# A change to a kernel

A Trainium2 kernel in raw Bass. Each change is traced through the code before it is run; then its result is given, and at the end why.

## The inputs

From the reference program:

~~~python
D_MODEL = 1024
BATCH = 1
SEQ = 512
DEPTH = 1
DEC_BATCH = 1
DEC_SEQ = 1024
PAST_LEN = 128
GRID_W = 64
N_Q_HEADS = 8
N_KV_HEADS = 2
GQA_GROUP = N_Q_HEADS // N_KV_HEADS
HEAD_DIM = 64
ATTN_WIDTH = N_Q_HEADS * HEAD_DIM
KV_WIDTH = N_KV_HEADS * HEAD_DIM
ROPE_THETA = 10000.0
Q_BLOCK = 128
M_HEADS = 4
M_HEAD_DIM = 128
M_WIDTH = M_HEADS * M_HEAD_DIM
M_CHUNK = 64
N_GATE_PRE = 4 * M_HEADS
D_FF = 2816
CONV_W = 3
EPS = 1e-6
IN_SIZES = (ATTN_WIDTH, KV_WIDTH, KV_WIDTH,
            M_WIDTH, M_WIDTH, M_WIDTH, M_WIDTH,
            N_GATE_PRE,
            D_MODEL, D_MODEL)
D_IN = ATTN_WIDTH + 2 * KV_WIDTH + 4 * M_WIDTH + N_GATE_PRE + 2 * D_MODEL
kernel_name = "hybrid_axial_gqa_mlstm_convffn_encoder"
_drawn_inputs = setup_inputs
def setup_inputs(seed: int = 0) -> dict:
    key = jax.random.key(seed)
    ks = jax.random.split(key, 24)
    f32 = jnp.float32
    def w(k, shape, fan_in):
        return jax.random.normal(k, shape, f32) * (fan_in ** -0.5)
    def gain(k, shape):
        return 1.0 + 0.05 * jax.random.normal(k, shape, f32)
    kb = jax.random.split(ks[17], 4)
    fbias = jnp.linspace(3.0, 6.0, M_HEADS, dtype=f32)
    b_if = jnp.concatenate([
        0.1 * jax.random.normal(kb[0], (M_HEADS,), f32),
        fbias + 0.1 * jax.random.normal(kb[1], (M_HEADS,), f32),
        0.1 * jax.random.normal(kb[2], (M_HEADS,), f32),
        fbias + 0.1 * jax.random.normal(kb[3], (M_HEADS,), f32)])
    b_if = jnp.tile(b_if[None], (DEPTH, 1))
    return {
        "x_prompt": jax.random.normal(ks[0], (BATCH, SEQ, D_MODEL), f32),
        "x_sample": jax.random.normal(ks[1], (DEC_BATCH, DEC_SEQ, D_MODEL), f32),
        "norm_mix_pre": gain(ks[2], (DEPTH, D_MODEL)),
        "w_in": w(ks[3], (DEPTH, D_MODEL, D_IN), D_MODEL),
        "b_if": b_if,
        "q_norm": gain(ks[4], (DEPTH, HEAD_DIM)),
        "k_norm": gain(ks[5], (DEPTH, HEAD_DIM)),
        "mlstm_norm": gain(ks[6], (DEPTH, M_WIDTH)),
        "w_attn_o": w(ks[7], (DEPTH, ATTN_WIDTH, D_MODEL), ATTN_WIDTH),
        "w_mlstm_o": w(ks[8], (DEPTH, M_WIDTH, D_MODEL), M_WIDTH),
        "w_out": w(ks[9], (DEPTH, D_MODEL, D_MODEL), D_MODEL),
        "norm_mix_post": gain(ks[10], (DEPTH, D_MODEL)),
        "norm_ffn_pre": gain(ks[11], (DEPTH, D_MODEL)),
        "w_up": w(ks[12], (DEPTH, D_MODEL, 2 * D_FF), D_MODEL),
        "conv_w": w(ks[13], (DEPTH, CONV_W, D_FF), CONV_W),
        "conv_b": 0.01 * jax.random.normal(ks[14], (DEPTH, D_FF), f32),
        "w_down": w(ks[15], (DEPTH, D_FF, D_MODEL), D_FF),
        "norm_ffn_post": gain(ks[16], (DEPTH, D_MODEL)),
    }
def setup_inputs(seed=0):
    import zlib
    import numpy as np
    out = dict(_drawn_inputs(seed))
    spreads = {}
    factors = {'q_norm': 8.0, 'k_norm': 8.0, 'conv_b': 8.0, 'mlstm_norm': 2.683}
    for name, (base, spread) in spreads.items():
        noise = np.random.default_rng([zlib.crc32(name.encode()), seed]).standard_normal(out[name].shape)
        drawn = base * np.exp(spread * noise) if base else spread * noise
        out[name] = __import__('jax').numpy.asarray(drawn.astype(out[name].dtype))
    for name, factor in factors.items():
        out[name] = (out[name] * factor).astype(out[name].dtype)
    return out
~~~

## The kernel

This version passes the check below. Parts that the changes do not touch are left out, as marked.

~~~python
# ... lines 1 to 4 stand in the diff
F32R = mybir.dt.float32r
ACT = mybir.ActivationFunctionType
ALU = mybir.AluOpType
AX_X = mybir.AxisListType.X
P = 128
D = 1024
KD = D // P
SEG_TILES = (4, 8)
NT = sum(SEG_TILES)
TOK = NT * P
CH = 512
NCH = TOK // CH
GRID_W = 64
HEAD = 64
NQ, NKV = 8, 2
# ... lines 20 to 22 left out
MH, MD = 4, 128
MW = MH * MD
# ... lines 25 to 35 left out
SEG_OF_CHUNK = [(0, 4), (4, 12), (4, 12)]
# ... lines 37 to 42 left out
def mm3(pe, out, w_hi, w_lo, x_hi, x_lo, first, last, **kw):
    pe.matmul(out, w_hi, x_hi, start=first, stop=False, **kw)
    pe.matmul(out, w_lo, x_hi, start=False, stop=False, **kw)
    return pe.matmul(out, w_hi, x_lo, start=False, stop=last, **kw)
def norm_and_qkv(nc, k):
    with ExitStack() as ctx:
        def sb(name, shape, dt=F32):
            return ctx.enter_context(nc.sbuf_tensor(name, shape, dt))
        used = []
        def sem(name):
            used.append(ctx.enter_context(nc.semaphore(name)))
            return used[-1]
        fill = k.fill
        WQ = QKV + N_GATE
        wq_hi = sb("wqkv_hi", [P, KD, WQ], F32R)
        wq_lo = sb("wqkv_lo", [P, KD, WQ], F32R)
        raw = sb("wqkv_raw", [P, 4, WQ])
# ... lines 60 to 69 left out
        v_hi, v_lo = sb("v_st_hi", [P, 2, NKV * HEAD], F32R), sb("v_st_lo", [P, 2, NKV * HEAD], F32R)
# ... lines 71 to 75 left out
        qkT_hi, qkT_lo = (sb(f"qkT_{s}", [P, 2, QK // P, P], F32R) for s in ("hi", "lo"))
# ... lines 77 to 93 left out
        v_copied, v_split, gates_placed = sem("v_copied"), sem("v_split_a"), sem("gates_placed")
# ... lines 95 to 102 left out
        def cols(t):
            return slice(t * P, (t + 1) * P)
# ... lines 105 to 109 left out
        def _(sp):
# ... lines 111 to 115 left out
            def load_w(kt):
                if kt >= 4:
                    sp.wait_ge(w_split, kt - 3)
                sp.dma_start(raw[:, kt % 4, 0:QKV], wv[kt, :, 0:QKV]).then_inc(w_in[kt % 4], 16)
                sp.dma_start(raw[:, kt % 4, QKV:WQ], wv[kt, :, COL_GATE:COL_GATE + N_GATE]).then_inc(w_in[kt % 4], 16)
# ... lines 121 to 124 left out
            def store_v(t):
                sp.wait_ge(v_split, t + 1)
                sp.dma_start(k.v_hi[cols(t), :], v_hi[:, t % 2, :].bitcast(F32)).then_inc(v_out[t % 2], 16)
                sp.dma_start(k.v_lo[cols(t), :], v_lo[:, t % 2, :].bitcast(F32)).then_inc(v_out[t % 2], 16)
# ... lines 129 to 161 left out
            for done in (h_out, v_out, qkT_out):
                for b in range(2):
                    sp.wait_ge(done[b], 32 * (NT // 2))
        @block.scalar
        def _(act):
            def statistics(t):
# ... lines 168 to 174 left out
                act.activation(stat[:, 2 + b:3 + b], stat[:, b:b + 1], ACT.Sqrt, scale=1.0 / D,
                               bias=k.eps[:, 0:1]).then_inc(rooted, 1)
# ... lines 177 to 182 left out
            def qk_stats(t):
# ... lines 184 to 200 left out
                act.activation(qstat[:, 1, :], qstat[:, 0, :], ACT.Sqrt, scale=1.0 / HEAD,
                               bias=k.eps[:, 0:1]).then_inc(qk_rooted, 1)
# ... lines 203 to 240 left out
        def _(dve):
# ... lines 242 to 245 left out
            def scale(t):
# ... lines 247 to 314 left out
        def _(pool):
# ... lines 316 to 339 left out
        def _(pe):
# ... lines 341 to 391 left out
class Projection:
    RAW, OUT, SLOTS, PASS = 2, 4, 10, 16
    def __init__(self, nc, ctx, k):
        def sb(name, shape, dt=F32):
            return ctx.enter_context(nc.sbuf_tensor(name, shape, dt))
        def sem(name):
            return ctx.enter_context(nc.semaphore(name))
        self.k, self.slots, self.pZ, self.begun, self.asked = k, self.SLOTS, None, 0, self.KEPT
        self.groups = 2 * NCH * self.PASS
        self.raw = sb("win_raw", [P, 2, KD, P])
        self.w_hi, self.w_lo = sb("win_hi", [P, 2, KD, P], F32R), sb("win_lo", [P, 2, KD, P], F32R)
# ... lines 403 to 406 left out
        self.hi_done, self.split = sem("win_hi_done"), sem("win_split")
        self.product, self.kept, self.h_free = sem("z_product"), sem("z_kept"), sem("hT_free")
    KEPT = KD
    def ends(self, start, units):
        out, done = [], start
# ... lines 412 to 421 left out
    def load_w(self, sp, g):
        if g >= self.groups:
            return
        _, tile = self.place(g)
# ... lines 426 to 472 left out
    def unit(self, pe, x):
# ... lines 474 to 483 left out
        done = mm3(pe, self.pZ[:, b, :], self.w_hi[:, b, kt, :], self.w_lo[:, b, kt, :],
# ... lines 485 to 493 left out
def attention(nc, k):
    with ExitStack() as ctx:
        def sb(name, shape, dt=F32):
            return ctx.enter_context(nc.sbuf_tensor(name, shape, dt))
        used = []
        def sem(name):
            used.append(ctx.enter_context(nc.semaphore(name)))
            return used[-1]
        H2 = HEAD
        fill = k.fill
        fill.pZ = ctx.enter_context(nc.psum_tensor("pZ_a", [P, 2, CH], F32))
        UNITS = [(g, c, NQ // NKV * g + j) for g in range(NKV) for c in range(NCH) for j in range(NQ // NKV)]
        KT = [SEG_OF_CHUNK[c][1] - SEG_OF_CHUNK[c][0] for _, c, _ in UNITS]
        STEPS = [(u, s) for u in range(len(UNITS)) for s in range(KT[u] // 2)]
        NU, NS = len(UNITS), len(STEPS)
        FIRST = [STEPS.index((u, 0)) for u in range(NU)] + [NS]
# ... lines 510 to 524 left out
        ones = sb("att_ones", [P, 2], F32R)
# ... lines 526 to 528 left out
        s_f, s_hi, s_lo = sb("p_fold", [P, CH]), sb("p_fold_hi", [P, CH], F32R), sb("p_fold_lo", [P, CH], F32R)
# ... lines 530 to 532 left out
        R = 64
        bias_i, bias_f = sb("bias_i", [R, 1]), sb("bias_f", [R, 1])
        gi, gf, t0, t1 = (sb(f"gate_{n}", [R, TOK]) for n in ("gi", "gf", "t0", "t1"))
# ... lines 536 to 547 left out
        added_up, weighed = sem("p_added"), sem("weighed")
# ... lines 549 to 555 left out
        def keys(u, step):
            first = SEG_OF_CHUNK[UNITS[u][1]][0] + 2 * step
# ... lines 558 to 585 left out
        def _(sp):
# ... lines 587 to 659 left out
        def _(pool):
# ... lines 661 to 674 left out
        def _(act):
# ... lines 676 to 735 left out
        def _(dve):
# ... lines 737 to 773 left out
            def invert(u):
# ... lines 775 to 779 left out
                dve.tensor_tensor(rwide[:, :, :], wide_ones, rinv[:, :].unsqueeze(2).to_broadcast([P, 4, P]),
                                  ALU.mult).then_inc(widened, 1)
            def normalise(u):
# ... lines 783 to 786 left out
                dve.tensor_tensor(o_out[:, u % 2, :], o_sum[:, u % 2, :], pD[0:H2, :], ALU.mult).then_inc(normed, 1)
            def scan(out_t, data1, op1, n):
                s0, s1 = ((0, SEG_TILES[0] * P), (SEG_TILES[0] * P, TOK))[n // 2]
                if n % 2 == 0:
                    dve.tensor_tensor_scan(out_t[0:32, s0:s1], g_ones[0:32, 0:s1 - s0], data1[0:32, s0:s1], 0.0,
                                           ALU.mult, op1).then_inc(g_dve, 1)
                else:
                    rev = slice(s1 - 1, s0 - 1 if s0 else None, -1)
                    dve.tensor_tensor_scan(out_t[32:64, rev], g_ones[32:64, 0:s1 - s0], data1[32:64, rev], 0.0,
                                           ALU.mult, op1).then_inc(g_dve, 1)
            def gate_scans(n):
                if n == 0:
                    dve.wait_ge(g_act, 5)
                    dve.scalar_tensor_tensor(out=gf[:, :], in0=gf[:, :], scalar=0.0, in1=t0[:, :],
                                             op0=ALU.min, op1=ALU.subtract).then_inc(g_dve, 1)
# ... lines 802 to 804 left out
                elif n == 5:
                    dve.wait_ge(g_dve, 5)
                    dve.tensor_tensor(gi[:, :], gi[:, :], t1[:, :], ALU.subtract).then_inc(g_dve, 1)
# ... lines 808 to 810 left out
                elif n == 10:
                    dve.wait_ge(g_dve, 10)
                    dve.tensor_scalar(gf[:, :], t0[:, :], -1.0, None, ALU.mult).then_inc(g_dve, 1)
                elif n == 11:
                    dve.wait_ge(g_dve, 11)
                    dve.tensor_tensor(t0[:, :], gf[:, :], t1[:, :], ALU.subtract).then_inc(g_dve, 1)
# ... lines 817 to 854 left out
        def _(pe):
# ... lines 856 to 875 left out
            def scores(i):
                u, step = STEPS[i]
                if step == 0:
                    pe.wait_ge(m_kept, u + 1)
                for a, kt in enumerate(keys(u, step)):
                    cols, j = slice(kt * P, (kt + 1) * P), 2 * i + a
                    if j >= 2:
                        pe.wait_ge(exped, j - 1)
                    pe.matmul(pS[:, j % 2, :], k_st[:, cols], q_st[:, u % 3, :], start=True, stop=False)
                    pe.matmul(pS[:, j % 2, :], k_m[0:H2 + 1, cols], q_m[0:H2 + 1, u % 3, :],
                              start=False, stop=True).then_inc(scored, 1)
            def weigh(i):
                u, step = STEPS[i]
# ... lines 889 to 894 left out
                for a, kt in enumerate(keys(u, step)):
                    cols = slice(a * CH, (a + 1) * CH)
# ... lines 897 to 899 left out
                last.then_inc(weighed, 1)
            def sums(u):
# ... lines 902 to 904 left out
                for qb in range(4):
                    cols = slice(qb * P, (qb + 1) * P)
                    pe.matmul(pD[:, 2 * qb:2 * qb + 2], s_hi[:, cols], ones[:, :], start=True, stop=False)
                    last = pe.matmul(pD[:, 2 * qb:2 * qb + 2], s_lo[:, cols], ones[:, :], start=False, stop=True)
                last.then_inc(summed, 1)
            def turn_inverse(u):
                pe.wait_ge(widened, u + 1)
                for qb in range(4):
                    last = pe.transpose(pD[:, qb * P:(qb + 1) * P], rwide[:, qb, :], k.ident[:, :])
                last.then_inc(r_turned, 1)
            def turn_gates(src, banks):
                for bank, n0, n1 in halves:
                    for t in range(n0, n1):
                        last = pe.transpose(banks[bank][:, (t - n0) * R:(t - n0 + 1) * R], src[:, t * P:(t + 1) * P],
                                            k.ident[0:R, 0:R])
# ... lines 920 to 922 left out
            for i in slots():
# ... lines 924 to 930 left out
                if i + 2 >= 0 and i + 2 < NS:
                    scores(i + 2)
# ... lines 933 to 943 left out
            sums(NU - 1)
            project(LAST_PART[1])
            turn_inverse(NU - 1)
            project(LAST_PART[2])
            pe.wait_ge(exped, 2 * NS)
            pe.wait_ge(g_dve, 12)
# ... lines 950 to 955 stand in the diff
            return ctx.enter_context(nc.sbuf_tensor(name, shape, dt))
        used = []
        def sem(name):
            used.append(ctx.enter_context(nc.semaphore(name)))
            return used[-1]
        fill = k.fill
        fill.pZ = ctx.enter_context(nc.psum_tensor("pZ_m", [P, 2, CH], F32))
        RING, MRING = 3, 4
        raw = sb("m_raw", [P, 2, 3, CH])
        negA = sb("negA_rows", [P, 2, TOK])
        negA_m = sb("negA_masked", [P, MRING, P])
        q_hi, q_lo = sb("mq_hi", [P, TOK], F32R), sb("mq_lo", [P, TOK], F32R)
        k_hi, k_lo = sb("mk_hi", [P, TOK], F32R), sb("mk_lo", [P, TOK], F32R)
        v_hi, v_lo = sb("mv_hi", [P, NT, MD], F32R), sb("mv_lo", [P, NT, MD], F32R)
        ones = sb("m_ones", [P, 2], F32R)
        w_all = sb("w_all", [P, RING, CH])
        w_hi, w_lo = sb("mw_hi", [P, RING, CH], F32R), sb("mw_lo", [P, RING, CH], F32R)
        w_sum = sb("w_sum", [P, 2, 2, CH])
        s_hi, s_lo = sb("w_sum_hi", [P, 2, CH], F32R), sb("w_sum_lo", [P, 2, CH], F32R)
        num = sb("h_num", [P, 2, CH])
# ... lines 976 to 981 stand in the diff
        pV = ctx.enter_context(nc.psum_tensor("pMV", [P, 2, 4, MD], F32))
        fixed, masked = sem("m_fixed"), sem("masked")
        raw_in, neg_in = [sem(f"m_raw_in{b}") for b in range(2)], [sem(f"neg_in{c}") for c in range(NCH)]
        hi_qk, split, a_ready = sem("m_hi"), sem("m_split"), sem("a_ready")
        v_turned, v_hi_done, v_split = sem("v_turned"), sem("v_hi_done"), sem("v_split")
        scored, decayed, multiplied = sem("m_scored"), sem("decayed"), sem("multiplied")
        hi_done, lo_done, weighed = sem("w_hi_done"), sem("w_lo_done"), sem("m_weighed")
        cleared, added_up = sem("w_sum_cleared"), sem("w_sum_added")
# ... lines 990 to 1015 stand in the diff
        def cut(c):
# ... lines 1017 to 1023 stand in the diff
            return last_of(j - 1) + 1 if j else 0
        def after(x, lag):
            return [j for j in range(NCH * MH) if last_of(j) + lag == x]
        def made_ready(x):
            n, m = divmod(x, NI)
            if m in PREPARE:
# ... lines 1030 to 1035 stand in the diff
            def load_qkv(j):
                n, c = divmod(j, NCH)
# ... lines 1038 to 1043 stand in the diff
                n, c = divmod(j, NCH)
# ... lines 1045 to 1050 stand in the diff
            load_qkv(0)
            load_neg(0)
            load_qkv(1)
            load_neg(1)
            load_neg(2)
            load_qkv(2)
            fill.load_ready(sp, START)
            for x in range(len(ITEMS)):
# ... lines 1059 to 1067 left out
                fill.load_ready(sp, START + sum(DUE[:x]))
            for g in ENDS[-1]:
                fill.store(sp, g)
            fill.wait_stores(sp, fill.groups)
        @block.gpsimd
        def _(pool):
            pool.memset(ones[:, :].bitcast(F32), 1.0).then_inc(fixed, 1)
# ... lines 1075 to 1083 stand in the diff
                pool.tensor_tensor(negA_m[:, y % MRING, :], negA[:, d, t0:t0 + P], k.mask[:, d, :],
# ... lines 1085 to 1093 stand in the diff
                    pool.memset(w_sum[:, j % 2, :, :], 0.0).then_inc(cleared, 1)
                    pool.wait_ge(cleared, j + 1)
# ... lines 1096 to 1101 stand in the diff
            for x in range(len(ITEMS)):
                while asked < len(DIAG) and DIAG[asked] <= x + 2:
                    mask(asked)
                    asked += 1
                add_up(x)
            pool.wait_ge(fixed, 1)
        @block.scalar
        def _(act):
            def prepare(j):
                n, c = divmod(j, NCH)
                b = j % 2
                act.wait_ge(raw_in[b], 48 * (j // 2 + 1))
                if n:
                    act.wait_ge(weighed, NI * (n - 1) + (LAST[0] + 1 if c == 0 else NI))
                act.activation(k_hi[:, cut(c)], raw[:, b, 1, :], ACT.Copy, scale=MD ** -0.5).then_inc(hi_qk, 1)
# ... lines 1117 to 1131 stand in the diff
                    y = DIAG.index(x)
                    act.wait_ge(masked, y + 1)
                    last = act.activation(w_all[:, x % RING, diag * P:(diag + 1) * P], negA_m[:, y % MRING, :],
                                          ACT.Exp, bias=bias)
                for lo, hi in ((b0, b1),) if diag is None else ((b0, diag), (diag + 1, b1)):
                    if lo < hi:
                        last = act.activation(w_all[:, x % RING, lo * P:hi * P],
# ... lines 1139 to 1149 stand in the diff
                if j:
                    act.wait_ge(h_turned, j)
                act.activation(num[:, 0, :], pN[:, 0, :], ACT.Copy).then_inc(copied_f, 1)
            prepare(0)
            decays(0)
            for x in range(len(ITEMS)):
                if x + 1 < len(ITEMS):
                    decays(x + 1)
# ... lines 1158 to 1163 stand in the diff
                    fill.keep(act, g)
                    fill.high(act, g + 2)
            for g in ENDS[-1]:
                fill.keep(act, g)
            keep_num(NCH * MH - 1)
        @block.vector
        def _(dve):
            def prepare(j):
                n, c = divmod(j, NCH)
                b = j % 2
                if n:
                    dve.wait_ge(decayed, NI * (n - 1) + (LAST[0] + 1 if c == 0 else NI))
                tiles = slice(4 * c, 4 * c + 4)
                dve.tensor_scalar(a_head[:, :, tiles], k.a_col[:, :, tiles, n], 1.0, None, ALU.mult).then_inc(a_ready, 1)
                dve.wait_ge(hi_qk, 2 * (j + 1))
                dve.scalar_tensor_tensor(out=k_lo[:, cut(c)], in0=raw[:, b, 1, :], scalar=MD ** -0.5,
                                         in1=k_hi[:, cut(c)].bitcast(F32), op0=ALU.mult,
                                         op1=ALU.subtract).then_inc(split, 1)
                dve.tensor_tensor(q_lo[:, cut(c)], raw[:, b, 0, :], q_hi[:, cut(c)].bitcast(F32),
                                  ALU.subtract).then_inc(split, 1)
# ... lines 1184 to 1200 stand in the diff
            def split_sums(j):
# ... lines 1202 to 1207 stand in the diff
                                  ALU.subtract).then_inc(sum_split, 1)
                dve.wait_ge(weighed, last_of(j) + 1)
                if j:
                    dve.wait_ge(h_turned, j)
                dve.tensor_copy(num[:, 1, :], pN[:, 1, :]).then_inc(copied_b, 1)
            def denominators(j):
                n, c = divmod(j, NCH)
                den = floor_c[:, 3, :, :]
                dve.wait_ge(den_done, j + 1)
                dve.tensor_copy(den.rearrange("p d b -> p (d b)"),
                                pV[:, 1, 0, 0:16].rearrange("p (x e) -> p x e", e=2)[:, :, 0]).then_inc(den_read, 1)
                dve.wait_ge(den_read, j + 1)
                dve.scalar_tensor_tensor(out=floor_c[:, 0, :, :], in0=den, scalar=-1.0, in1=den,
                                         op0=ALU.mult, op1=ALU.max).then_inc(steps, 1)
                dve.wait_ge(steps, 3 * j + 1)
                dve.tensor_tensor(floor_c[:, 1, :, :], floor_c[:, 0, :, :], k.floor[:, :, 4 * c:4 * c + 4, n],
                                  ALU.max).then_inc(steps, 1)
                dve.wait_ge(steps, 3 * j + 2)
                dve.reciprocal(floor_c[:, 2, :, :], floor_c[:, 1, :, :]).then_inc(steps, 1)
            def divide(j):
                n, c = divmod(j, NCH)
                dve.wait_ge(steps, 3 * j + 3)
# ... lines 1230 to 1235 stand in the diff
                                      ALU.mult).then_inc(scaled, 1)
                dve.wait_ge(scaled, 2 * j + 2)
                dve.tensor_tensor(k.h_sum[:, 4 * c:4 * c + 4, n, :], part[:, 0, :, :], part[:, 1, :, :],
                                  ALU.add).then_inc(added, 1)
            prepare(0)
            multiply(0)
            for x in range(len(ITEMS) + TAIL):
                if x + 1 < len(ITEMS):
# ... lines 1244 to 1254 stand in the diff
                for j in after(x, SUMS):
                    split_sums(j)
                for j in after(x, DENOMINATOR):
                    denominators(j)
            dve.wait_ge(added, NCH * MH)
        @block.tensor
        def _(pe):
            def project(n):
                fill.run(pe, n)
            def prepare(j):
                n, c = divmod(j, NCH)
                b = j % 2
                pe.wait_ge(raw_in[b], 48 * (j // 2 + 1))
                if j:
                    pe.wait_ge(v_split, j)
                divided = sum(1 for y in range(NCH * MH) if last_of(y) + TURN <= ready_at[j])
                if divided:
                    pe.wait_ge(scaled, 2 * divided)
# ... lines 1273 to 1302 stand in the diff
                    pe.wait_ge(scaled, 2 * j)
                for d in range(2):
                    for b in range(4):
                        out = pV[:, 1, 0, 2 * (4 * d + b):2 * (4 * d + b) + 2]
                        cols = slice(b * P, (b + 1) * P)
                        pe.matmul(out, s_hi[:, d, cols], ones[:, :], start=True, stop=False)
                        last = pe.matmul(out, s_lo[:, d, cols], ones[:, :], start=False, stop=True)
                last.then_inc(den_done, 1)
            def turn_back(j, readied):
                pe.wait_ge(copied_f, j + 1)
                pe.wait_ge(copied_b, j + 1)
                pe.wait_ge(den_read, j + 1)
                pe.wait_ge(v_split, readied)
                for d in range(2):
                    for b in range(4):
                        last = pe.transpose(pV[:, d, b, :], num[:, d, b * P:(b + 1) * P], k.ident[:, :])
                last.then_inc(h_turned, 1)
            ready_at = {0: -1}
            for x in range(len(ITEMS)):
# ... lines 1322 to 1327 left out
            scores(0)
            scores(1)
            for x in range(len(ITEMS) + TAIL):
                for j in after(x, TURN):
                    turn_back(j, sum(1 for r in ready_at.values() if r < x))
                if x < len(ITEMS):
                    for j in made_ready(x):
                        prepare(j)
# ... lines 1336 to 1348 stand in the diff
        def sb(name, shape, dt=F32):
            return ctx.enter_context(nc.sbuf_tensor(name, shape, dt))
        def sem(name):
            return ctx.enter_context(nc.semaphore(name))
        gain = sb("m_gain", [P, MH])
        sq = sb("m_sq", [P, 2, NT, MD])
        hn = sb("m_hn", [P, 2, NT, MD])
# ... lines 1356 to 1367 left out
        def _(sp):
            for h in range(MH):
                sp.dma_start(gain[:, h:h + 1], k.mlstm_norm[h * MD:(h + 1) * MD].rearrange("(p a) -> p a", a=1))\
# ... lines 1371 to 1378 left out
        def _(act):
            def m_hi(h):
                act.wait_ge(gated, h + 1)
                act.activation(k.b_hi[:, MH + h, :], mT_st[:, h % 2, :], ACT.Copy).then_inc(m_hi_done, 1)
# ... lines 1383 to 1386 left out
            for h in range(MH):
# ... lines 1388 to 1390 left out
                act.activation(stat[:, h % 2, 1, :], stat[:, h % 2, 0, :], ACT.Sqrt, scale=1.0 / MD,
                               bias=k.eps[:, 0:1]).then_inc(rooted, 1)
# ... lines 1393 to 1395 left out
                act.activation(k.b_hi[:, h, :], k.a_T[:, h, :], ACT.Copy).then_inc(a_hi_done, 1)
# ... lines 1397 to 1400 left out
        def _(pool):
            k.ffn.begin(pool)
            for a in range(MW // P):
                pool.wait_ge(a_hi_done, a + 1)
                pool.tensor_tensor(k.b_lo[:, a, :], k.a_T[:, a, :], k.b_hi[:, a, :].bitcast(F32),
                                   ALU.subtract).then_inc(a_split, 1)
            pool.wait_ge(a_split, MW // P)
        @block.vector
        def _(dve):
            def sums(h):
# ... lines 1411 to 1413 left out
                dve.tensor_reduce(stat[:, h % 2, 0, :], sq[:, h % 2, :, :], AX_X, ALU.add).then_inc(summed, 1)
            def scale(h):
# ... lines 1416 to 1422 left out
                dve.tensor_tensor(hn[:, h % 2, :, :], k.h_sum[:, :, h, :],
                                  stat[:, h % 2, 2, :].unsqueeze(2).to_broadcast([P, NT, MD]),
                                  ALU.mult).then_inc(scaled, 1)
            def gate(h):
# ... lines 1427 to 1430 left out
                dve.scalar_tensor_tensor(out=mT_st[:, h % 2, :], in0=pT[:, h % 2, :, :].rearrange("p t d -> p (t d)"),
                                         scalar=gain[:, h:h + 1], in1=sig_o[:, h % 2, :],
                                         op0=ALU.mult, op1=ALU.mult).then_inc(gated, 1)
            def m_lo(h):
                dve.wait_ge(m_hi_done, h + 1)
                dve.tensor_tensor(k.b_lo[:, MH + h, :], mT_st[:, h % 2, :], k.b_hi[:, MH + h, :].bitcast(F32),
                                  ALU.subtract).then_inc(m_split, 1)
# ... lines 1438 to 1451 left out
        def _(pe):
# ... lines 1453 to 1459 left out
def late_half(nc, k):
    with ExitStack() as ctx:
        def sem(name):
            return ctx.enter_context(nc.semaphore(name))
        X_hi, X_lo = k.b_hi, k.b_lo
        KB = MW // P
        def allocate(stack):
            def sb(name, shape, dt=F32):
                return stack.enter_context(nc.sbuf_tensor(name, shape, dt))
# ... lines 1469 to 1488 left out
        sb = allocate(ctx)
        y_sum = sb("y_sum", [P, NT, D])
        v_hi, v_lo = sb("wv_hi", [P, KD, P], F32R), sb("wv_lo", [P, KD, P], F32R)
# ... lines 1492 to 1500 left out
        with ExitStack() as banks:
# ... lines 1502 to 1505 left out
            pN = banks.enter_context(nc.psum_tensor("pNormed", [P, D], F32))
        pG = ctx.enter_context(nc.psum_tensor("pG", [P, NCH, CH], F32))
        pV = ctx.enter_context(nc.psum_tensor("pVal", [P, NCH, CH], F32))
# ... lines 1509 to 1511 left out
        product, mixed, added = sem("b_product"), sem("mixed"), sem("m_added2")
# ... lines 1513 to 1538 left out
        def cut(c):
            return slice(c * CH, (c + 1) * CH)
        def cols(t):
            return slice(t * P, (t + 1) * P)
# ... lines 1543 to 1551 left out
        def _(sp):
# ... lines 1553 to 1645 left out
        def _(pool):
# ... lines 1647 to 1657 left out
        def _(act):
# ... lines 1659 to 1716 left out
            for t in range(NT):
# ... lines 1718 to 1722 left out
                act.activation(f_stat[:, 1, t:t + 1], f_stat[:, 0, t:t + 1], ACT.Sqrt, scale=1.0 / D,
                               bias=k.eps[:, 0:1]).then_inc(rooted, 1)
        @block.vector
        def _(dve):
# ... lines 1727 to 1796 left out
            def split(at, b, n, hi, lo, used, count):
# ... lines 1798 to 1884 left out
            def scale(t):
# ... lines 1886 to 1897 left out
        def _(pe):
# ... lines 1899 to 1995 left out
class Loops:
    def __init__(self, ctx, nc):
        def sem(name):
            return ctx.enter_context(nc.semaphore(name))
# ... lines 2000 to 2011 left out
def clear(nc, semaphores):
    with nc.Block() as block:
        @block.gpsimd
        def _(pool):
            for s in semaphores:
                pool.sem_clear(s)
def constants(nc, k):
    made = k.made
    with nc.Block() as block:
        @block.gpsimd
        def _(pool):
# ... lines 2023 to 2034 left out
def encoder_block(nc, x, norm_mix_pre, w_in, b_if, q_norm, k_norm, mlstm_norm_w, w_attn_o, w_mlstm_o, w_out,
# ... lines 2036 to 2041 left out
    def scratch(name, shape, dt=F32):
        return nc.dram_tensor(name, shape, dt).ap()
    k.v_hi, k.v_lo = (scratch(f"v_{s}_scratch", (TOK, NKV * HEAD)) for s in ("hi", "lo"))
# ... lines 2045 to 2048 left out
    k.negA = scratch("negA_scratch", (2 * MH, TOK))
    k.mergedT, k.x1 = scratch("mergedT_scratch", (D, TOK)), scratch("x1_scratch", (TOK, D))
    with ExitStack() as ctx:
        def sb(stack, name, shape, dt=F32):
            return stack.enter_context(nc.sbuf_tensor(name, shape, dt))
        k.ident, k.mask = sb(ctx, "ident", [P, P]), sb(ctx, "mask", [P, 2, P])
        k.eps, k.one = sb(ctx, "eps", [P, 1]), sb(ctx, "one", [P, 1])
# ... lines 2056 to 2068 left out
        k.b_hi, k.b_lo = (sb(ctx, f"branch_{s}", [P, 2 * MW // P, TOK], F32R) for s in ("hi", "lo"))
# ... lines 2070 to 2082 left out
def kernel(**inputs):
# ... lines 2084 to 2095 left out
    args = [nc.dram_tensor(n, a.shape, mybir.dt.from_np(a.dtype), kind="ExternalInput").ap()
            for n, a in arrays.items()]
    args.append(nc.dram_tensor("out_y", (TOK, D), F32, kind="ExternalOutput").ap())
# ... lines 2099 to 2102 left out
~~~

## The check

Each version is built for the chip and then run in the instruction-level simulator with its race detector on. The run must end, and the outputs must be finite and agree with the reference within bounds. A version can fail by a data race, a semaphore race, a deadlock, NaN or inf, wrong values, a read of memory that it has not written, or a refusal by the build. The simulator fills memory that was never written with NaN and refuses most reads of bytes that still belong to an earlier tile.

## Change 1, to the kernel above

~~~diff
--- before.py
+++ after.py
@@ -1,4 +1,5 @@
 from contextlib import ExitStack
+from dataclasses import dataclass
 import concourse.bass as bass
 from concourse import mybir
 F32 = mybir.dt.float32
@@ -950,6 +951,18 @@
             turn_gates(gi, gate_banks[0])
             turn_gates(t0, gate_banks[1])
     return used
+@dataclass
+class Item:
+    c: int
+    s: int
+    i: int
+    d: int
+    b0: int
+    b1: int
+    diag: int
+    @property
+    def cols(self):
+        return slice(self.b0 * P, self.b1 * P)
 def mlstm(nc, k):
     with ExitStack() as ctx:
         def sb(name, shape, dt=F32):
@@ -976,6 +989,11 @@
         floor_c = sb("floor_c", [P, 4, 2, 4])
         part = sb("h_part", [P, 2, 4, MD])
         a_head = sb("a_head", [P, 2, NT])
+        k_tok = part[:, 0, :, :]
+        kt_hi, kt_lo = (a[:, 0, :].rearrange("p (b d) -> p b d", d=MD) for a in (s_hi, s_lo))
+        c_hi, c_lo = sb("state_hi", [P, 2, MD], F32R), sb("state_lo", [P, 2, MD], F32R)
+        n_col, m_col, k_decay = sb("state_n", [P, 2]), sb("state_m", [P, 2]), sb("k_decay", [P, 4])
+        q_all = part[:, 1, :, :].rearrange("p b d -> p (b d)")
         k.h_sum = sb("h_sum", [P, NT, MH, MD])
         pS = ctx.enter_context(nc.psum_tensor("pMS", [P, 2, CH], F32))
         pN = ctx.enter_context(nc.psum_tensor("pMN", [P, 2, CH], F32))
@@ -990,26 +1008,32 @@
         sum_hi, sum_split, den_done, den_read = sem("w_sum_hi_s"), sem("w_sum_split"), sem("den_done"), sem("den_read")
         copied_f, copied_b, steps = sem("copied_f"), sem("copied_b"), sem("m_steps")
         h_turned, scaled, added = sem("h_turned"), sem("m_scaled"), sem("m_added")
+        weights_k, k_turned, k_scaled, k_hi_done, k_split = (sem("k_decayed"), sem("k_turned"), sem("k_scaled"),
+                                                             sem("kt_hi_done"), sem("kt_split"))
+        state_done, state_hi, state_split, q_joined = sem("state_done"), sem("state_hi_done"), sem("state_split"), sem("q_joined")
+        edges, carried = sem("state_edges"), sem("state_carried")
         block = ctx.enter_context(nc.Block())
-        STEPS = [(c, i) for c in range(NCH) for i in range(*SEG_OF_CHUNK[c])]
+        STEPS = [(c, i) for c in range(NCH) for i in range(4 * c, 4 * c + 4)]
         ONE = []
-        for s, (c, i) in enumerate(STEPS):
-            r = i - 4 * c
-            if r <= 3:
-                ONE.append((s, 0, max(r, 0), 4, r if r >= 0 else None))
-            if r >= 0:
-                ONE.append((s, 1, 0, min(r, 3) + 1, r if r <= 3 else None))
+        for c in range(NCH):
+            for r in range(4):
+                ONE += [Item(c, 4 * c + r, 4 * c + r, 0, r, 4, r), Item(c, 4 * c + r, 4 * c + r, 1, 0, r + 1, r)]
+            if c:
+                ONE.append(Item(c, None, None, 2 - c, 0, 4, None))
         NS, NI = len(STEPS), len(ONE)
-        LAST = [max(m for m, x in enumerate(ONE) if STEPS[x[0]][0] == c) for c in range(NCH)]
+        LAST = [max(m for m, one in enumerate(ONE) if one.c == c) for c in range(NCH)]
         ITEMS = [(n, m) for n in range(MH) for m in range(NI)]
-        FIRST = [n * NI + min(m for m, x in enumerate(ONE) if x[0] == s) for n in range(MH) for s in range(NS)]
-        DIAG = [x for x, (n, m) in enumerate(ITEMS) if ONE[m][4] is not None]
-        PREPARE = {3: 1, 6: 2, 16: 0}
+        FIRST = [n * NI + min(m for m, one in enumerate(ONE) if one.s == s) for n in range(MH) for s in range(NS)]
+        DIAG = [x for x, (n, m) in enumerate(ITEMS) if ONE[m].diag is not None]
+        CARRIED = [min(m for m, one in enumerate(ONE) if one.s is None and one.d == d) for d in range(2)]
+        PREPARE = {3: 1, 12: 2, 21: 0}
+        PREPARED = [m for m, c in sorted(PREPARE.items()) if c]
+        LEAVES, EDGE, STATE = (1, 2), (2 * CH - 1, 2 * CH), {5: 0, 14: 1}
         SUMS, DENOMINATOR, TURN, DIVIDE = 1, 2, 3, 4
         TAIL = DIVIDE
         FIRST_WAY = {}
         for x, (n, m) in enumerate(ITEMS):
-            FIRST_WAY.setdefault((NCH * n + STEPS[ONE[m][0]][0], ONE[m][1]), x)
+            FIRST_WAY.setdefault((NCH * n + ONE[m].c, ONE[m].d), x)
         START = fill.begun
         DUE = units_by_slot(fill.groups * KD - START, len(ITEMS), front=10)
         ENDS = fill.ends(START, DUE)
@@ -1017,7 +1041,7 @@
             return slice(c * CH, (c + 1) * CH)
         def chunk(x):
             n, m = ITEMS[x]
-            return NCH * n + STEPS[ONE[m][0]][0]
+            return NCH * n + ONE[m].c
         def last_of(j):
             return NI * (j // NCH) + LAST[j % NCH]
         def first_of(j):
@@ -1030,6 +1054,12 @@
                 j = NCH * n + PREPARE[m] + (NCH if PREPARE[m] == 0 else 0)
                 return [j] if j < NCH * MH else []
             return []
+        def inter(t):
+            n, c = divmod(t - 1, 2)
+            return NI * n + CARRIED[1 - c]
+        def state_of(x, lag):
+            n, m = divmod(x, NI)
+            return [(n, STATE[m - lag])] if m - lag in STATE else []
         zrow = k.zT.rearrange("(a p) t -> a p t", p=P)
         @block.sync
         def _(sp):
@@ -1038,6 +1068,7 @@
                 if j >= 2:
                     sp.wait_ge(split, 2 * (j - 1))
                     sp.wait_ge(v_turned, j - 1)
+                    sp.wait_ge(k_turned, sum(1 for y in range(j - 1) if y % NCH))
                 for x, a in enumerate((n, MH + n, 2 * MH + n)):
                     sp.dma_start(raw[:, j % 2, x, :], zrow[a, :, cut(c)]).then_inc(raw_in[j % 2], 16)
             def load_neg(j):
@@ -1045,6 +1076,8 @@
                 if n:
                     sp.wait_ge(decayed, last_of(j - NCH) + 1)
                     sp.wait_ge(masked, sum(1 for x in DIAG if x <= last_of(j - NCH)))
+                    if c:
+                        sp.wait_ge(weights_k, 2 * (n - 1) + c)
                 for d in range(2):
                     sp.dma_start(negA[:, d, cut(c)], k.negA[d * MH + n, cut(c)].partition_broadcast(P))\
                       .then_inc(neg_in[c], 16)
@@ -1075,9 +1108,8 @@
             def mask(y):
                 x = DIAG[y]
                 n, m = ITEMS[x]
-                s, d, _, _, b = ONE[m]
-                c = STEPS[s][0]
-                t0 = (4 * c + b) * P
+                c, d = ONE[m].c, ONE[m].d
+                t0 = (4 * c + ONE[m].diag) * P
                 pool.wait_ge(neg_in[c], 32 * (n + 1))
                 if y >= MRING:
                     pool.wait_ge(decayed, DIAG[y - MRING] + 1)
@@ -1085,9 +1117,7 @@
                                    ALU.add).then_inc(masked, 1)
             def add_up(x):
                 n, m = ITEMS[x]
-                s, d, b0, b1, _ = ONE[m]
-                j = chunk(x)
-                cols = slice(b0 * P, b1 * P)
+                d, j, cols = ONE[m].d, chunk(x), ONE[m].cols
                 if x == first_of(j):
                     if j >= 2:
                         pool.wait_ge(sum_split, j - 1)
@@ -1096,6 +1126,13 @@
                 pool.wait_ge(multiplied, x + 1)
                 if x:
                     pool.wait_ge(added_up, x)
+                if ONE[m].s is None:
+                    pool.tensor_scalar(q_all, w_all[:, x % RING, :], n_col[:, d:d + 1], None, ALU.mult)\
+                        .then_inc(carried, 1)
+                    pool.wait_ge(carried, 2 * n + ONE[m].c)
+                    pool.tensor_tensor(w_sum[:, j % 2, d, :], w_sum[:, j % 2, d, :], q_all,
+                                       ALU.add).then_inc(added_up, 1)
+                    return
                 pool.tensor_tensor(w_sum[:, j % 2, d, cols], w_sum[:, j % 2, d, cols], w_all[:, x % RING, cols],
                                    ALU.add).then_inc(added_up, 1)
             asked = 0
@@ -1117,15 +1154,39 @@
                 act.activation(q_hi[:, cut(c)], raw[:, b, 0, :], ACT.Copy).then_inc(hi_qk, 1)
                 act.wait_ge(v_turned, j + 1)
                 act.activation(v_hi[:, 4 * c:4 * c + 4, :], pV[:, 0, :, :], ACT.Copy).then_inc(v_hi_done, 1)
+            def weigh_keys(n, d):
+                c = LEAVES[d]
+                t = 2 * n + d
+                edge = negA[:, d, EDGE[d]:EDGE[d] + 1]
+                act.wait_ge(a_ready, NCH * n + c + 1)
+                act.wait_ge(neg_in[c], 32 * (n + 1))
+                if t:
+                    act.wait_ge(k_scaled, t)
+                act.activation(m_col[:, d:d + 1], edge, ACT.Copy, scale=-1.0).then_inc(edges, 1)
+                act.activation(k_decay[:, :], a_head[:, d, 4 * c:4 * c + 4], ACT.Exp, bias=edge).then_inc(weights_k, 1)
+            def keep_keys(n, d):
+                t = 2 * n + d
+                act.wait_ge(k_scaled, t + 1)
+                if t:
+                    act.wait_ge(den_done, NCH * n + d)
+                act.activation(kt_hi, k_tok, ACT.Copy).then_inc(k_hi_done, 1)
+            def keep_state(n, d):
+                act.wait_ge(state_done, 2 * n + d + 1)
+                if n:
+                    act.wait_ge(weighed, NI * (n - 1) + CARRIED[d] + 1)
+                act.activation(c_hi[:, d, :], pV[:, 0, 0, :], ACT.Copy).then_inc(state_hi, 1)
             def decays(x):
                 n, m = ITEMS[x]
-                s, d, b0, b1, diag = ONE[m]
-                c, i = STEPS[s]
+                c, i, d, b0, b1, diag = ONE[m].c, ONE[m].i, ONE[m].d, ONE[m].b0, ONE[m].b1, ONE[m].diag
                 if x >= RING:
                     act.wait_ge(lo_done, x - RING + 1)
                     act.wait_ge(added_up, x - RING + 1)
+                if i is None:
+                    act.wait_ge(edges, 2 * n + d + 1)
+                    act.activation(w_all[:, x % RING, :], negA[:, d, cut(c)], ACT.Exp, bias=m_col[:, d:d + 1]).then_inc(decayed, 1)
+                    return
                 bias = a_head[:, d, i:i + 1]
-                act.wait_ge(a_ready, NCH * n + max(c, i // 4) + 1)
+                act.wait_ge(a_ready, NCH * n + c + 1)
                 if x == first_of(chunk(x)):
                     act.wait_ge(neg_in[c], 32 * (n + 1))
                 if diag is not None:
@@ -1139,11 +1200,11 @@
                                               negA[:, d, c * CH + lo * P:c * CH + hi * P], ACT.Exp, bias=bias)
                 last.then_inc(decayed, 1)
             def keep_hi(x):
-                s, d, b0, b1, _ = ONE[ITEMS[x][1]]
+                cols = ONE[ITEMS[x][1]].cols
                 act.wait_ge(multiplied, x + 1)
                 if x >= RING:
                     act.wait_ge(weighed, x - RING + 1)
-                act.activation(w_hi[:, x % RING, b0 * P:b1 * P], w_all[:, x % RING, b0 * P:b1 * P],
+                act.activation(w_hi[:, x % RING, cols], w_all[:, x % RING, cols],
                                ACT.Copy).then_inc(hi_done, 1)
             def keep_num(j):
                 act.wait_ge(weighed, last_of(j) + 1)
@@ -1158,6 +1219,12 @@
                 keep_hi(x)
                 for j in made_ready(x):
                     prepare(j)
+                    if j % NCH:
+                        weigh_keys(j // NCH, j % NCH - 1)
+                for n, d in state_of(x, -1):
+                    keep_keys(n, d)
+                for n, d in state_of(x, 1):
+                    keep_state(n, d)
                 for j in after(x, SUMS):
                     keep_num(j)
                 for g in ENDS[x - 1] if x else ():
@@ -1184,17 +1251,51 @@
                 dve.wait_ge(v_hi_done, j + 1)
                 dve.tensor_tensor(v_lo[:, tiles, :], pV[:, 0, :, :], v_hi[:, tiles, :].bitcast(F32),
                                   ALU.subtract).then_inc(v_split, 1)
+            def scale_keys(n, d):
+                t = 2 * n + d
+                dve.wait_ge(k_turned, t + 1)
+                dve.wait_ge(weights_k, t + 1)
+                done = sum(1 for y in range(NCH * MH) if last_of(y) + DIVIDE < NI * n + PREPARED[d] + 1)
+                if done:
+                    dve.wait_ge(added, done)
+                dve.scalar_tensor_tensor(out=k_tok, in0=pV[:, 1, :, :], scalar=MD ** -0.5,
+                                         in1=k_decay[:, :].unsqueeze(2).to_broadcast([P, 4, MD]),
+                                         op0=ALU.mult, op1=ALU.mult).then_inc(k_scaled, 1)
+            def split_keys(n, d):
+                t = 2 * n + d
+                dve.wait_ge(k_hi_done, t + 1)
+                dve.tensor_tensor(kt_lo, k_tok, kt_hi.bitcast(F32),
+                                  ALU.subtract).then_inc(k_split, 1)
+            def split_state(n, d):
+                dve.wait_ge(state_hi, 2 * n + d + 1)
+                if n:
+                    dve.wait_ge(added_up, NI * (n - 1) + CARRIED[d] + 1)
+                dve.tensor_copy(n_col[:, d:d + 1], pV[:, 0, 1, 0:1]).then_inc(state_split, 1)
+                dve.tensor_tensor(c_lo[:, d, :], pV[:, 0, 0, :], c_hi[:, d, :].bitcast(F32),
+                                  ALU.subtract).then_inc(state_split, 1)
             def multiply(x):
                 n, m = ITEMS[x]
-                s, d, b0, b1, _ = ONE[m]
-                cols = slice(b0 * P, b1 * P)
+                s, cols = ONE[m].s, ONE[m].cols
+                if s is None:
+                    t = 2 * n + ONE[m].c
+                    if t > 1:
+                        dve.wait_ge(added_up, inter(t - 1) + 1)
+                    divided = sum(1 for y in range(NCH * MH) if last_of(y) + DIVIDE < x)
+                    if divided:
+                        dve.wait_ge(added, divided)
+                    dve.tensor_tensor(q_all, q_hi[:, cut(ONE[m].c)].bitcast(F32), q_lo[:, cut(ONE[m].c)].bitcast(F32),
+                                      ALU.add).then_inc(q_joined, 1)
+                    dve.wait_ge(q_joined, t)
+                    dve.wait_ge(decayed, x + 1)
+                    dve.tensor_tensor(w_all[:, x % RING, :], w_all[:, x % RING, :], q_all,
+                                      ALU.mult).then_inc(multiplied, 1)
+                    return
                 dve.wait_ge(decayed, x + 1)
                 dve.wait_ge(scored, NS * n + s + 1)
                 dve.tensor_tensor(w_all[:, x % RING, cols], w_all[:, x % RING, cols],
                                   pS[:, (NS * n + s) % 2, cols], ALU.mult).then_inc(multiplied, 1)
             def keep_lo(x):
-                s, d, b0, b1, _ = ONE[ITEMS[x][1]]
-                cols = slice(b0 * P, b1 * P)
+                cols = ONE[ITEMS[x][1]].cols
                 dve.wait_ge(hi_done, x + 1)
                 dve.tensor_tensor(w_lo[:, x % RING, cols], w_all[:, x % RING, cols],
                                   w_hi[:, x % RING, cols].bitcast(F32), ALU.subtract).then_inc(lo_done, 1)
@@ -1202,6 +1303,7 @@
                 dve.wait_ge(added_up, last_of(j) + 1)
                 if j:
                     dve.wait_ge(den_done, j)
+                dve.wait_ge(state_done, 2 * (j // NCH) + (2 if j % NCH else 1))
                 dve.tensor_copy(s_hi[:, :, :], w_sum[:, j % 2, :, :]).then_inc(sum_hi, 1)
                 dve.wait_ge(sum_hi, j + 1)
                 dve.tensor_tensor(s_lo[:, :, :], w_sum[:, j % 2, :, :], s_hi[:, :, :].bitcast(F32),
@@ -1230,6 +1332,9 @@
                 dve.wait_ge(h_turned, j + 1)
                 if j:
                     dve.wait_ge(added, j)
+                carry = sum(1 for t in range(1, 2 * MH + 1) if inter(t) < last_of(j) + DIVIDE)
+                if carry:
+                    dve.wait_ge(added_up, inter(carry) + 1)
                 for d in range(2):
                     dve.tensor_tensor(part[:, d, :, :], pV[:, d, :, :],
                                       floor_c[:, 2, d, :].unsqueeze(2).to_broadcast([P, 4, MD]),
@@ -1244,11 +1349,17 @@
                     multiply(x + 1)
                 if x < len(ITEMS):
                     keep_lo(x)
+                    for n, d in state_of(x, 0):
+                        split_keys(n, d)
                 for j in after(x, DIVIDE):
                     divide(j)
                 if x < len(ITEMS):
                     for j in made_ready(x):
                         prepare(j)
+                    for n, d in state_of(x, -1):
+                        scale_keys(n, d)
+                    for n, d in state_of(x, 1):
+                        split_state(n, d)
                 if 0 < x < len(ITEMS):
                     for g in ENDS[x - 1]:
                         fill.low(dve, g + 2)
@@ -1273,30 +1384,50 @@
                 for a in range(4):
                     last = pe.transpose(pV[:, 0, a, :], raw[:, b, 2, a * P:(a + 1) * P], k.ident[:, :])
                 last.then_inc(v_turned, 1)
+                if c:
+                    if divided and j > 1:
+                        pe.wait_ge(den_read, divided)
+                    for a in range(4):
+                        last = pe.transpose(pV[:, 1, a, :], raw[:, b, 1, a * P:(a + 1) * P], k.ident[:, :])
+                    last.then_inc(k_turned, 1)
+            def state(n, d):
+                c = LEAVES[d]
+                pe.wait_ge(k_split, 2 * n + d + 1)
+                pe.wait_ge(v_split, NCH * n + c + 1)
+                for a in range(4):
+                    mm3(pe, pV[:, 0, 0, :], kt_hi[:, a, :], kt_lo[:, a, :], v_hi[:, 4 * c + a, :], v_lo[:, 4 * c + a, :],
+                        a == 0, a == 3)
+                for a in range(4):
+                    pe.matmul(pV[:, 0, 1, 0:2], kt_hi[:, a, :], ones[:, :], start=a == 0, stop=False)
+                    last = pe.matmul(pV[:, 0, 1, 0:2], kt_lo[:, a, :], ones[:, :], start=False, stop=a == 3)
+                last.then_inc(state_done, 1)
             def scores(t):
                 n, s = divmod(t, NS)
                 c, i = STEPS[s]
-                pe.wait_ge(split, 2 * (NCH * n + max(c, i // 4) + 1))
+                pe.wait_ge(split, 2 * (NCH * n + c + 1))
                 if t >= 2:
                     pe.wait_ge(multiplied, FIRST[t - 1])
                 mm3(pe, pS[:, t % 2, :], k_hi[:, i * P:(i + 1) * P], k_lo[:, i * P:(i + 1) * P],
                     q_hi[:, cut(c)], q_lo[:, cut(c)], True, True).then_inc(scored, 1)
             def weigh(x):
                 n, m = ITEMS[x]
-                s, d, b0, b1, _ = ONE[m]
-                c, i = STEPS[s]
+                c, i, d, cols = ONE[m].c, ONE[m].i, ONE[m].d, ONE[m].cols
                 j = NCH * n + c
                 pe.wait_ge(lo_done, x + 1)
-                pe.wait_ge(v_split, NCH * n + max(c, i // 4) + 1)
+                if i is None:
+                    pe.wait_ge(state_split, 4 * n + 2 * d + 2)
+                    value_hi, value_lo = c_hi[:, d, :], c_lo[:, d, :]
+                else:
+                    pe.wait_ge(v_split, j + 1)
+                    value_hi, value_lo = v_hi[:, i, :], v_lo[:, i, :]
                 first = x == FIRST_WAY[j, d]
                 if first and j:
                     pe.wait_ge(copied_b if d else copied_f, j)
-                cols = slice(b0 * P, b1 * P)
                 hi, lo = w_hi[:, x % RING, cols], w_lo[:, x % RING, cols]
                 free = dict(skip_group_check=True)
-                pe.matmul(pN[:, d, cols], v_hi[:, i, :], hi, start=first, stop=False, **free)
-                pe.matmul(pN[:, d, cols], v_hi[:, i, :], lo, start=False, stop=False, **free)
-                pe.matmul(pN[:, d, cols], v_lo[:, i, :], hi, start=False, stop=True, **free).then_inc(weighed, 1)
+                pe.matmul(pN[:, d, cols], value_hi, hi, start=first, stop=False, **free)
+                pe.matmul(pN[:, d, cols], value_hi, lo, start=False, stop=False, **free)
+                pe.matmul(pN[:, d, cols], value_lo, hi, start=False, stop=True, **free).then_inc(weighed, 1)
             def denominators(j):
                 pe.wait_ge(sum_split, j + 1)
                 if j:
@@ -1336,13 +1467,17 @@
                     due = START + sum(DUE[:x + 1]) - fill.begun
                     project(due - due // 2)
                     n, m = ITEMS[x]
-                    t = NS * n + ONE[m][0]
-                    if FIRST[t] == x and t + 2 < NS * MH:
-                        scores(t + 2)
+                    if ONE[m].s is not None:
+                        t = NS * n + ONE[m].s
+                        if FIRST[t] == x and t + 2 < NS * MH:
+                            scores(t + 2)
                     weigh(x)
                     project(due // 2)
                 for j in after(x, SUMS):
                     denominators(j)
+                if x < len(ITEMS):
+                    for n, d in state_of(x, 0):
+                        state(n, d)
     return used
 def mlstm_norm(nc, k):
     with ExitStack() as ctx:
~~~

### Trace

1. Hunks in order.
 - Import, and `Item` with `cols`.
 - New tiles: `state_hi/lo`, `n_col`, `m_col`, `k_decay`. Aliases: `k_tok` on `part[:, 0]`, `q_all` on `part[:, 1]`, `kt_hi/kt_lo` on `s_hi/s_lo[:, 0]`.
 - Twelve new semaphores. `STEPS`/`ONE` rebuilt so each chunk takes only its own keys, plus a carry item for chunks 1 and 2. New `PREPARE`, `STATE`, `CARRIED`, `inter`, `state_of`.
 - Sync: extra waits on `k_turned` and `weights_k`.
 - Pool: carry branch in `add_up`, reading `n_col`.
 - ACT: `weigh_keys`, `keep_keys`, `keep_state`, carry branch of `decays`.
 - DVE: `scale_keys`, `split_keys`, `split_state`, carry branch of `multiply`, extra waits in `split_sums` and `divide`.
 - PE: key transposes into `pV[:, 1]`, `state` into `pV[:, 0]`, carry branch of `weigh`, guard on `scores`.

2. Item table. Chunk 0 gives m = 0..7. Chunk 1 gives 8..15 plus carry m=16 with d = 2-1 = 1. Chunk 2 gives 17..24 plus carry m=25 with d=0. NI=26, NS=12, `LAST`=[7,16,25], `CARRIED`=[25,16], FIRST = 0,2,4,6,8,10,12,14,17,19,21,23. SUMS/DENOMINATOR/TURN/DIVIDE for chunk 0 fall at 8,9,10,11; for chunk 1 at 17..20; for chunk 2 at the next head's 0..3.

3. Is the algebra right? Forward keys of chunk 1 feed chunk 2 (`LEAVES[0]=1`, edge token 1023); backward keys of chunk 2 feed chunk 1 (`LEAVES[1]=2`, edge 1024). Key weight exp(a+negA_edge) times exp(negA_t-negA_edge), the latter via `m_col = -edge`, gives the old exp(a+negA_t). `state` yields [dk, dv] and `weigh` contracts dk with q·decay. `w_sum` gains q·decay·n, summed later over partitions. The values agree.

4. Can `scores(t+2)` deadlock over the carry? For t=7 PE at x=14 waits `multiplied` >= FIRST[8] = 17, so item 16 must be multiplied. `multiply(16)` is the first call of DVE trip 15. It needs `decays(16)` (ACT trip 15: lo_done >= 14, added_up >= 14, `edges` >= 2 from trip 12) and trip 14 finished: `keep_lo(14)` through `keep_hi(14)` with weighed >= 12, and `split_keys(0,1)` through `keep_keys` at ACT trip 13, whose den_done wait is skipped only for t=0 and is 1 here, from PE at 8. None needs PE past x=13. At x=23 the wait is 26, item 25, and the same chain holds. No cycle appears.

5. PSUM bank `pV[:, 0]`. `state(0,0)` at x=5 follows `v_split` >= 2. Its readers are `keep_state` and then `split_state` at trip 6. The next PE writer is `turn_back(0)` at x=10, which waits `copied_f` and `copied_b`, issued at trip 8 behind those readers in the ACT and DVE streams, which the Trainium skill's tensor page calls strict FIFO. For `state(0,1)` at 14, `v_split` >= 3 follows prepare(2) at 12, which waits `scaled` for the turn at 10. Ordered.

6. Bank `pV[:, 1]`. Key transposes at x=3 and 12 are read by `scale_keys` at DVE trips 4 and 13. The denominators at 8 and 17 wait `sum_split`, later on DVE. `if divided and j > 1` adds `den_read`. Closed.

7. Aliases. `kt_hi`: `keep_keys` waits den_done 3n+d, and `split_sums` waits `state_done` 2n+1 or 2n+2. `k_tok`: `scale_keys` waits `added` for divides at trip 3 or 11, both before trips 4 and 13. `q_all`: carry `multiply` waits `added` (divides at 11, 20) and the earlier `inter`; `divide` waits `added_up` of the last carry. No divide lands at trip 15 or 24, so no self-wait.

8. `m_col` overwritten at the next head's m=3 while `decays(25)` may read it? `weigh_keys` waits `a_ready`, whose DVE `prepare` waits `decayed` NI*n. Closed.

9. New reader of `n_col`: who writes it, and what orders it? Writer: `dve.tensor_copy(n_col[:, d:d + 1], pV[:, 0, 1, 0:1]).then_inc(state_split, 1)` in `split_state`, called under `state_of(x, 1)`: DVE trip 6 for d=0, trip 15 for d=1. Reader: Pool `pool.tensor_scalar(q_all, w_all[:, x % RING, :], n_col[:, d:d + 1], ...)`, preceded by `pool.wait_ge(multiplied, x + 1)` and `pool.wait_ge(added_up, x)`. Pool never waits on `state_split`.
 - d=0, item 25: `multiply(25)` is issued on DVE trip 24, long after `split_state` at trip 6, so `multiplied` >= 26 covers it.
 - d=1, item 16: `multiply(16)` opens DVE trip 15. `split_state(0,1)` comes later in the same trip, after `keep_lo(15)`. `multiplied` >= 17 therefore precedes the write.

10. Could another wait on Pool order it indirectly? Masks pulled before `add_up(16)` (`DIAG[asked] <= x + 2`) wait `neg_in` and `decayed`; `added_up` is Pool's own; `carried` comes after the read. Decays of items up to 18 need at most lo_done 16, that is `keep_lo(15)`, which is also ahead of `split_state` on DVE. No edge leads from `state_split` to Pool. PE's `state_split` wait in `weigh` protects only `c_hi/c_lo`.

11. Actual order in head 0. By step 4 PE at x=14 holds `scores(9)` until multiplied is 17, and `state(0,1)` comes after `scores(9)` and `weigh(14)`. So the sums are not even computed when Pool is released. Pool has at most items 14 and 15 before item 16, while the writer still needs three score matmuls, three weighing matmuls, twenty state matmuls, an ACT copy and a DVE copy. Pool probably reads the unwritten column, NaN in the simulator. In later heads it reads the previous head's column; `split_state`'s `added_up` wait covers only head n-1's carry.

12. `weigh(16)` waits `state_split` 4n+4 and `c_hi` rewriting waits `weighed`; those close. The new tiles add about 2 KiB per partition; a total cannot be formed from the printed lines.

13. Weighing: the only fault found is the unordered pair Pool read / DVE write of `n_col[:, 1]` at item 16, unordered on every schedule. The race detector is expected to report it. The same access may also show as NaN or an unwritten read in head 0, which is the main alternative label.

Verdict before the run: it fails with a data race (chance of passing: 4 in 100).

### Result

The version read memory that it had not written, or went out of bounds.

~~~text
RuntimeError: Attempt to read data for sbuf tensor state_n (id: 94) accessed memory that's potentially conflicting with
  - h_lo1 (line 51, 
~~~

## Trying a fix

Step 9 found this fault: the message's `state_n` is the tile `n_col`, which Pool reads in `add_up` at item 16 without waiting on `state_split`. The refused bytes, listed against `h_lo1`, fit step 11's unwritten column. The message is cut after `line 51`.

~~~diff
--- before.py
+++ after.py
@@ -1128,4 +1128,5 @@
                     pool.wait_ge(added_up, x)
                 if ONE[m].s is None:
+                    pool.wait_ge(state_split, 4 * n + 2 * d + 2)
                     pool.tensor_scalar(q_all, w_all[:, x % RING, :], n_col[:, d:d + 1], None, ALU.mult)\
                         .then_inc(carried, 1)
~~~

Count 4n+2d+2 includes the `n_col` copy, and is the count `weigh` uses. No cycle appears: at DVE trip 15 `multiply(16)`, `keep_lo(15)` and `split_state(0,1)` need nothing from Pool's item 16, and `state(0,1)` on PE needs only `multiplied` 17. At item 25 the count is already passed. The rewrite of `n_col` already waits on `added_up`. The remaining risk is a second fault, in the many aliases or the values, that the early stop hid. Chance of passing: 84 in 100.

The patched version passed the check.

The run confirms that the added wait ends the refused read and that nothing else fails the check; the patched version was not run on a chip. The patch cures the fault. Pool gives up running item 16 ahead of `split_state`, and waits one DVE instruction beyond the `n_col` copy: count 4n+2d+1 would do by the code, untested. The forecast's "needs only `multiplied` 17" is false: `state(0, 1)` also waits for `k_split` 2 and `v_split` 3.

## Why change 1 failed

The rule, from the Trainium skill's big-picture page, is that engines synchronize only through semaphores: a reader on another engine is ordered behind a write only by a wait that leads back to it. Before the change Pool's `add_up` read only `w_sum`, its own sum, and `w_all`, which `multiplied`, `cleared` and `added_up` cover. `n_col` is a third operand, and none of these waits covers it at item 16.

A chip would be harmed too (not run): Pool would likely use leftover bytes in head 0 and the previous head's sum later, spoiling the denominators.

The trace in hindsight. Steps 9 to 11 reached the cause; the error is in step 13, which expected the race detector to report the pair and made the unwritten read "the main alternative label". It assumed without checking that the race detector objects before the read itself is refused.

Step 11 already held the deciding order: Pool is released with some twenty-six matmuls and two copies still to come, so in head 0 the read comes first. That column has no earlier writer, and the stated check refuses most reads of bytes that still belong to an earlier tile. Step 11 expected NaN there instead. In later heads the column has been written, so only there would a race be the natural first report. Step 1 also miscounts: the diff adds eleven new semaphores, not twelve.

To carry over. When a new tile gains a reader on a second engine, look for a wait on the reader's engine that leads back to the write. It may be on the writer's semaphore, or on one raised after the write, as `multiplied` 26 is at item 25. A wait on a third engine that does not lead to the reader, here `weigh` on PE, does not cover it. If the first trip's read precedes any write of those bytes through the new tile, and is a read that the check refuses (it refuses most), forecast the unwritten read rather than the race.
